# A change to a kernel

A Trainium2 kernel in raw Bass for eight cores. Each change is traced through the code before it is run; then its result is given, and at the end why.

## The inputs

From the reference program:

~~~python
D_MODEL = 1024
BATCH = 2
SEQ = 16384
DEPTH = 4
N_MIXERS = 2
N_A = (DEPTH + 1) // 2
N_B = DEPTH // 2
CONV_WIDTH = 31
CONV_INNER = D_MODEL
POOL_INNER = D_MODEL
POOL_WINDOWS = (2, 4, 8, 16)
POOL_GROUPS = len(POOL_WINDOWS)
POOL_GC = POOL_INNER // POOL_GROUPS
RMS_EPS = 1e-6
LN_EPS = 1e-5
def setup_inputs(seed: int = 0) -> dict:
    key = jax.random.key(seed)
    ks = jax.random.split(key, 16)
    D, EA, EB = D_MODEL, CONV_INNER, POOL_INNER
    nrm = jax.random.normal
    f32 = jnp.float32
    return {
        "x": nrm(ks[0], (BATCH, SEQ, D), f32),
        "norm_g": 1.0 + 0.05 * nrm(ks[1], (DEPTH, D), f32),
        "final_g": 1.0 + 0.05 * nrm(ks[2], (D,), f32),
        "conv_w_in": nrm(ks[3], (N_A, D, 3 * EA), f32) * D ** -0.5,
        "conv_dw": nrm(ks[4], (N_A, CONV_WIDTH, EA), f32) * CONV_WIDTH ** -0.5,
        "conv_dw_b": 0.02 * nrm(ks[5], (N_A, EA), f32),
        "conv_ln_g": 1.0 + 0.05 * nrm(ks[6], (N_A, EA), f32),
        "conv_ln_b": 0.02 * nrm(ks[7], (N_A, EA), f32),
        "conv_w_out": nrm(ks[8], (N_A, EA, D), f32) * EA ** -0.5,
        "pool_w_in": nrm(ks[9], (N_B, D, 2 * EB), f32) * D ** -0.5,
        "pool_w_grp": nrm(ks[10], (N_B, POOL_GROUPS, POOL_GC, POOL_GC), f32) * POOL_GC ** -0.5,
        "pool_b_grp": 0.02 * nrm(ks[11], (N_B, EB), f32),
        "pool_scale": 1.0 + 0.1 * nrm(ks[12], (N_B, EB), f32),
        "pool_w_out": nrm(ks[13], (N_B, EB, D), f32) * EB ** -0.5,
    }
~~~

## The kernel

This version passes the check below. Parts that the changes do not touch are left out, as marked.

~~~python
import numpy as np
import concourse.bass as bass
import concourse.mybir as mybir
from concourse.bass_utils import run_bass_kernel_spmd
from contextlib import ExitStack
F32 = mybir.dt.float32
BF16 = mybir.dt.bfloat16
ALU = mybir.AluOpType
AF = mybir.ActivationFunctionType
NCORES = 8
D = 1024
NQ = 8
SEQ = 16384
TOK_PER_CORE = 4096
HALO = 128
# ... lines 16 to 18 left out
NT = 3
P = 8
S = 176
TT = P * S
S0 = (0, 64, 128)
LEN = (64, 64, 48)
N = (512, 512, 384)
XOFF = (0, 4096, 8192)
# ... lines 27 to 29 left out
HC = 4
# ... lines 31 to 37 stand in the diff
P_BG = 72
# ... lines 39 to 47 left out
def w_fold(j, i):
    return 96 + 10 * j + i
NW = 116
def layer(g):
    return g // NLAY, g % NLAY, (g % NLAY) // 2
def is_conv(g):
    return (g % NLAY) % 2 == 0
def conv_no(g):
    return 2 * (g // NLAY) + (g % NLAY) // 2
RING = []
PLACE = {}
EVICT = {}
EVENTS = {}
def _ring(kind, *key):
    PLACE[(kind,) + key] = len(RING)
# ... lines 63 to 72 stand in the diff
            for c in range(3):
                for qq in range(2):
                    _ring("a", g, qq, c)
                    _ring("b", g, qq, c)
            for qq in range(2, NQ):
# ... lines 78 to 85 stand in the diff
                    _ring("u", g, h, b)
# ... lines 87 to 95 left out
def _piece(key, source, place):
    PIECE[key] = len(PIECES)
    PIECES.append((source, PLACE[place]))
def _make_pieces():
    for g in range(NG):
        j = layer(g)[2]
        if is_conv(g):
# ... lines 103 to 112 stand in the diff
        for e in range(NQ):
            _piece((g, "Z", e), ("w", w_conv(j, 16 + e) if is_conv(g) else w_pool(j, e)), ("z", g, 2, e))
# ... lines 115 to 119 left out
def hn_no(g, c):
    return 8 * (3 * g + c)
def build_program():
    nc = bass.Bass("TRN2", target_bir_lowering=False, dynamic_dma_scratch_size=8192)
    x_d = nc.dram_tensor("x", [128, NT, 8 * TT], F32, kind="ExternalInput").ap()
    w_d = nc.dram_tensor("w", [NW, 128, 1024], F32, kind="ExternalInput").ap()
# ... lines 126 to 136 stand in the diff
            return es.enter_context(nc.sbuf_tensor(name, shape, dt))
        def sem(name):
            return es.enter_context(nc.semaphore(name))
        x_sb = [sb(f"x{c}", [128, NQ, N[c]], F32) for c in range(3)]
        slot = [sb(f"slot{i}", [128, NQ, 512], BF16) for i in range(4)]
        vreg = sb("vreg", [128, 8 * TT], BF16)
        u_sb = [sb(f"u{i}", [128, P, US], BF16) for i in range(2)]
        uph = [sb(f"uph{i}", [128, 8, US], BF16) for i in range(2)]
        vph = [sb(f"vph{i}", [128, 8, S], BF16) for i in range(2)]
        sqph = sb("sqph", [128, 8, S], BF16)
# ... lines 147 to 159 stand in the diff
        prm = sb("prm_sb", [128, NPRM], F32)
        PM = sb("PM", [128, 13, 128], BF16)
        ones = sb("ones", [128, 128], BF16)
        epsr = sb("epsr", [128, 1], F32)
        zero1 = sb("zero1", [128, 1], F32)
        bs = sb("bs", [128, 16], F32)
        ps = [es.enter_context(nc.psum_tensor(f"ps{i}", [128, 512], F32)) for i in range(8)]
        v_ch = vreg[:].rearrange("r (q p s) -> r q p s", q=NQ, p=P)
        uT = vreg[:].rearrange("r (b c) -> r b c", b=NB)
# ... lines 169 to 181 stand in the diff
        d_u = [sem(f"d_u{i}") for i in range(2)]
        d_uph = [sem(f"d_uph{i}") for i in range(2)]
        d_vw = [sem(f"d_vw{i}") for i in range(2)]
        d_v = [sem(f"d_v{i}") for i in range(8)]
        d_band = [sem(f"d_band{i}") for i in range(2)]
        d_prev = [sem(f"d_prev{j}") for j in range(2)]
        d_st = [sem(f"d_st{i}") for i in range(4)]
# ... lines 189 to 193 left out
        def sz(g, c):
# ... lines 195 to 208 stand in the diff
            def free_bank(kind, *key):
                n = PLACE[(kind,) + key]
                if n >= 4:
                    kind, count = RING[n - 4]
                    q.wait_ge(evict_sem[kind], count)
                return ps[n % 4]
            def weights(*key):
                n = PIECE[key]
                q.wait_ge(d_w[n % NS], 16 * (n // NS + 1))
            def wslot(*key):
                return PIECE[key] % NS
# ... lines 220 to 258 left out
            def stat(g, e):
# ... lines 260 to 265 left out
                for gr in range(8):
                    first, end = e == 0 and gr == 0, e == NQ - 1 and gr == 7
                    q.matmul(out=ps[7][:, 0:S], lhsT=PM[:, 12, :], rhs=vph[e % 2][:, gr, :], start=first, stop=end,
                             skip_group_check=True)
# ... lines 270 to 289 stand in the diff
                o, w = free_bank("z", g, c, e), wslot(g, "Z", e)
                for k in range(NQ):
                    mm = q.matmul(out=o[:, 0:N[c]], lhsT=wr[:, w, k * 128:k * 128 + 128], rhs=hn(g, c)[:, k, :],
# ... lines 293 to 307 left out
            def pool(g, c, e):
# ... lines 309 to 319 left out
                for i in range(LEN[c] // 16):
# ... lines 321 to 326 left out
                    if left:
                        lt = uT[:, b - 1, :] if b else prevT[j][:, :]
                        mm = q.matmul(out=o, lhsT=lt[:, e * 128:e * 128 + 128], rhs=PM[:, 4 + e // 2, :],
                                      start=False, stop=True)
                mm.then_inc(m_pool, 1)
            def proj_o(g, c, e):
                if c == 0:
                    weights(g, "O", e)
                o, w = free_bank("o", g, c, e), wslot(g, "O", e)
# ... lines 336 to 342 stand in the diff
                mm.then_inc(m_p, 1)
            q.wait_ge(g_const, 1)
            for g in range(NG):
                t, L, j = layer(g)
                if is_conv(g):
# ... lines 348 to 358 left out
                    for e in range(2, NQ):
                        for c in range(3):
# ... lines 361 to 369 stand in the diff
                            proj_z(g, c, e)
# ... lines 371 to 393 left out
        def scalar_program(q):
            def square_x(t, L, c, e):
                n = rms_no(t, L, c)
                if e == 0 and n:
                    q.wait_ge(m_rms, n)
                if L == 0:
                    if e % 4 == 0:
                        q.wait_ge(d_x[c][e // 4], 16 * (t + 1))
                else:
                    q.wait_ge(v_x, 24 * (4 * t + L - 1) + 8 * c + e + 1)
                q.activation(out=sq[:, e, 0:N[c]], in_=x_sb[c][:, e, :], func=AF.Square).then_inc(a_sq, 1)
# ... lines 405 to 434 stand in the diff
                q.wait_ge(m_stat, n)
                q.activation(out=sqph[:], in_=vph[e % 2][:], func=AF.Square).then_inc(a_vsq, 1)
            def ln_root(g):
                n = conv_no(g)
                q.wait_ge(m_stat, 8 * n + 8)
                q.activation(out=s1[:], in_=ps[7][:, 0:S], func=AF.Square).then_inc(a_mu2, 1)
# ... lines 441 to 454 stand in the diff
                q.activation(out=uT[:, b, h * 512:h * 512 + 512], in_=bank("u", g, h, b)[:, :],
                             func=AF.Copy).then_inc(a_uT, 1)
            q.wait_ge(g_const, 1)
            q.wait_ge(d_prm, 16)
            for g in range(NG):
                t, L, j = layer(g)
                if L == 0:
# ... lines 462 to 465 left out
                    root(t, 0, 0)
# ... lines 467 to 472 stand in the diff
                            if L == 0 and c == 0:
                                root(t, 0, 1 + e)
                                if e == 0:
                                    for k in range(NQ):
                                        square_x(t, 0, 2, k)
# ... lines 478 to 486 stand in the diff
                            silu_z(g, c, e)
                            if c == 0 and e == 0:
                                square_v(g, 6)
                            if c == 0 and e == 1:
# ... lines 491 to 503 stand in the diff
                            copy_u(g, h, b)
# ... lines 505 to 516 left out
        def vector_program(q):
            def norm(g, c, ks=range(NQ)):
                t, L, _ = layer(g)
                n = rms_no(t, L, c)
                for k in ks:
# ... lines 522 to 529 stand in the diff
                n = rms_no(t, 4, c)
                for k in ks:
                    if k == 0:
                        q.wait_ge(a_r, n + 1)
# ... lines 534 to 538 left out
                    q.scalar_tensor_tensor(out=fst[:, k * N[c]:(k + 1) * N[c]], in0=x_sb[c][:, k, :],
                                           scalar=pcol(P_GAIN + 32 + k), in1=rr[n % 2][:, 0:N[c]],
                                           op0=ALU.mult, op1=ALU.mult).then_inc(v_fin, 1)
            def next_norm(t, L, c, ks):
                if L == 3:
                    final(t, c, ks)
# ... lines 545 to 567 stand in the diff
                    q.wait_ge(m_stat, 8 * n + e - 1)
                    q.wait_ge(d_vw[w], 16 * (4 * n + e // 2))
                for h in range(4):
# ... lines 571 to 573 left out
                    q.tensor_tensor(out=vph[w][:, 2 * h:2 * h + 2, :],
# ... lines 575 to 591 stand in the diff
                q.scalar_tensor_tensor(out=s2[:], in0=ps[7][:, S:2 * S], scalar=LN_EPS, in1=s1[:],
                                       op0=ALU.add, op1=ALU.subtract).then_inc(v_var, 1)
                q.wait_ge(a_lnr, n + 1)
# ... lines 595 to 619 stand in the diff
                q.wait_ge(a_sz, EVICT[("z", g, c, e)])
                q.scalar_tensor_tensor(out=sz(g, c)[:, e, :], in0=ps[4 + m % 3][:, 0:N[c]],
                                       scalar=bs[:, j * 8 + e:j * 8 + e + 1], in1=sz(g, c)[:, e, :],
                                       op0=ALU.add, op1=ALU.mult).then_inc(v_pg, 1)
# ... lines 624 to 635 stand in the diff
            q.tensor_tensor(out=bs[:], in0=prm[:, P_BG:P_BG + 16], in1=prm[:, P_SC:P_SC + 16],
                            op=ALU.mult).then_inc(v_bs, 1)
            q.wait_ge(v_bs, 1)
            q.wait_ge(g_const, 1)
            for g in range(NG):
                t, L, j = layer(g)
                if is_conv(g):
# ... lines 643 to 652 left out
                                norm(g, 2)
# ... lines 654 to 674 stand in the diff
                        for e in range(NQ):
# ... lines 676 to 688 left out
        def gpsimd_program(q):
            def load(*key):
                n = PIECE[key]
                (src, i), place = PIECES[n][0], None
                if n >= NS:
                    q.wait_ge(m_p, PIECES[n - NS][1] + 1)
                if src == "w":
                    piece = w_d[i]
                else:
                    j, i = i
                    if key[0] < NLAY:
                        for k in range(4):
                            q.wait_ge(d_st[k], 32 * (j + 1))
                    piece = wps[j, i].rearrange("r k c -> r (k c)")
                q.dma_start(out=wr[:, n % NS, :], in_=piece).then_inc(d_w[n % NS], 16)
            def build(n, e):
                w = e % 2
                if 8 * n + e >= 2:
                    q.wait_ge(m_conv, 4 * (8 * n + e - 1))
                q.wait_ge(d_band[w], 16 * (4 * n + e // 2 + 1))
                q.tensor_tensor(out=cw[w][:].rearrange("r g (c i) -> r g c i", i=P),
                                in0=band[w][:].rearrange("r (g i) -> r g i", i=P).unsqueeze(2)
                                .to_broadcast([128, 8 * NJ, 16, P]),
# ... lines 712 to 798 stand in the diff
                    q.wait_ge(v_fin, 24 * (t - 1) + 8 * c + 4 * i + 4)
                h = 4 * N[c]
                q.dma_start(out=x_sb[c][:, 4 * i:4 * i + 4, :].rearrange("r k n -> r (k n)"),
                            in_=x_d[:, t, XOFF[c] + i * h:XOFF[c] + i * h + h]).then_inc(d_x[c][i], 16)
# ... lines 803 to 810 left out
                q.dma_start(out=band[e % 2][:], in_=band_d[n % 2, e]).then_inc(d_band[e % 2], 16)
# ... lines 812 to 817 stand in the diff
                n, w = conv_no(g), e % 2
                q.wait_ge(d_u[w], 16 * (4 * n + e // 2 + 1))
# ... lines 820 to 826 left out
            def v_in(g, e):
# ... lines 828 to 837 left out
                q.dma_start(out=v_ch[:, e, :, :].rearrange("r p s -> r (p s)"),
                            in_=vd[e].rearrange("g (c p) s -> (g c) (p s)", p=P)).then_inc(d_v[e], 16)
            def ln_rows(g):
# ... lines 841 to 853 stand in the diff
                            in_=stage[:, (8 * j + k) % 4, :, :]).then_inc(d_st[k % 4], 16)
            q.dma_start(out=prm[:], in_=prm_d[:]).then_inc(d_prm, 16)
# ... lines 856 to 858 left out
            load_band(0, 1)
# ... lines 860 to 866 stand in the diff
                    n = conv_no(g)
# ... lines 868 to 875 left out
                    u_in(g, 1)
                    for e in range(2, NQ):
                        load_band(n, e)
                        u_out(g, e)
# ... lines 880 to 888 stand in the diff
                    v_in(g, 7)
# ... lines 890 to 895 stand in the diff
                    q.wait_ge(m_pool, 24 * (n - 1) + 8)
                    q.wait_ge(a_uT, 22 * n)
# ... lines 898 to 928 left out
def _prep_core_inputs(c, x, common):
    b, s0 = c // 4, (c % 4) * TOK_PER_CORE
    xc = np.zeros((NT * TT, D), np.float32)
    start = s0 == 0
    if start:
# ... lines 934 to 943 stand in the diff
    pm = np.zeros((128, 13, 128), np.float32)
    tt = np.arange(128)
    for gi, w in enumerate(WINDOWS):
# ... lines 947 to 951 left out
        for kind, m in ((0, band / w - eye), (1, (dprev < w).astype(np.float32) / w), (2, band / cnt[None, :] - eye)):
# ... lines 953 to 962 left out
def kernel(x, norm_g, final_g, conv_w_in, conv_dw, conv_dw_b, conv_ln_g, conv_ln_b, conv_w_out,
# ... lines 964 to 966 left out
    for l in range(4):
# ... lines 968 to 974 stand in the diff
# ... lines 975 to 980 left out
        for p in range(P):
            for i in range(NJ):
                for p2 in range(P):
# ... lines 984 to 990 stand in the diff
        pout = np.asarray(pool_w_out[j], np.float32)
# ... lines 992 to 1008 left out
    out = np.empty((2, SEQ, D), np.float32)
# ... lines 1010 to 1018 stand in the diff
~~~

## The check

Each version is built for the chip and then run in the instruction-level simulator with its race detector on. The run must end, and the outputs must be finite and agree with the reference within bounds. A version can fail by a data race, a semaphore race, a deadlock, NaN or inf, wrong values, a read of memory that it has not written, or a refusal by the build. The simulator fills memory that was never written with NaN and refuses most reads of bytes that still belong to an earlier tile.

## Change 1, to the kernel above

~~~diff
--- before.py
+++ after.py
@@ -31,7 +31,7 @@
 US = S + HC
 NLAY = 4
 NG = NLAY * NT
-NS = 14
+NS = 16
 P_GAIN = 0
 P_LNG = 40
 P_LNB = 56
@@ -63,10 +63,9 @@
     EVENTS[kind] = EVENTS.get(kind, 0) + 1
     EVICT[(kind,) + key] = EVENTS[kind]
     RING.append((kind, EVENTS[kind]))
-def _fold(j):
-    for k in range(8):
-        for h in range(2):
-            _ring("fold", j, k, h)
+FOLD = {}
+for _i in range(16):
+    FOLD.setdefault((4 + (_i >= 9), (_i // 3 if _i < 9 else (_i - 9) // 3)), []).append((_i // 2, _i % 2))
 def _make_ring():
     for g in range(NG):
         if is_conv(g):
@@ -78,8 +77,9 @@
                 for c in range(3):
                     _ring("a", g, qq, c)
                     _ring("b", g, qq, c)
-                if g == 0 and qq in (3, 5):
-                    _fold((qq - 3) // 2)
+                    if g in (0, 2):
+                        for k, h in FOLD.get((qq, c), ()):
+                            _ring("fold", g // 2, k, h)
         else:
             for h in range(2):
                 for b in range(NB):
@@ -103,10 +103,9 @@
             for qq in range(NQ):
                 for part in range(2):
                     _piece((g, "A", qq, part), ("w", w_conv(j, 2 * qq + part)), ("ab"[part], g, qq, 2))
-                if g == 0 and qq in (3, 5):
-                    f = (qq - 3) // 2
+                if g in (0, 2) and qq == 3:
                     for i in range(10):
-                        _piece((g, "F", f, i), ("w", w_fold(f, i)), ("fold", f, 7, 1))
+                        _piece((g, "F", i), ("w", w_fold(j, i)), ("fold", j, 7, 1))
         else:
             for i in range(8):
                 _piece((g, "U", i), ("p", (j, i)), ("u", g, i // 4, NB - 1))
@@ -126,11 +125,11 @@
     band_d = nc.dram_tensor("band", [2, 8, 128, 8 * NJ * 8], F32, kind="ExternalInput").ap()
     prm_d = nc.dram_tensor("prm", [128, NPRM], F32, kind="ExternalInput").ap()
     pm_d = nc.dram_tensor("pm", [128, 13 * 128], F32, kind="ExternalInput").ap()
-    scr_d = nc.dram_tensor("scr", [128, 2048], F32, kind="ExternalInput").ap()
+    scr_d = nc.dram_tensor("scr", [2, 128, 1024], F32, kind="ExternalInput").ap()
     out_d = nc.dram_tensor("out", [128, NT, 8 * TT], F32, kind="ExternalOutput").ap()
     ud = nc.dram_tensor("ud", [8, 8, 128, US], BF16, kind="Internal").ap()
     vd = nc.dram_tensor("vd", [8, 8, 128, S], BF16, kind="Internal").ap()
-    lnd = nc.dram_tensor("lnd", [2, 8, S], F32, kind="Internal").ap()
+    lnd = nc.dram_tensor("lnd", [2 * TT], F32, kind="Internal").ap()
     wps = nc.dram_tensor("wps", [2, 8, 128, 2, 512], BF16, kind="Internal").ap()
     with ExitStack() as es:
         def sb(name, shape, dt):
@@ -147,13 +146,12 @@
         cw = [sb(f"cw{i}", [128, 8 * NJ, 128], BF16) for i in range(2)]
         wr = sb("wr", [128, NS, 1024], BF16)
         sq = sb("sq", [128, NQ, 512], BF16)
-        tmp = [sb(f"tmp{i}", [128, 512], F32) for i in range(3)]
-        lnl = sb("lnl", [128, 512], F32)
+        tmp = [sb(f"tmp{i}", [128, 2, 512], F32) for i in range(2)]
         rr = [sb(f"rr{i}", [128, 512], F32) for i in range(2)]
         s1 = sb("s1", [128, S], F32)
         s2 = sb("s2", [128, S], F32)
         rst = sb("rst", [128, 2, S], F32)
-        rb = sb("rb", [128, 2 * TT], F32)
+        rb = [sb(f"rb{c}", [128, 2, N[c]], F32) for c in range(3)]
         band = [sb(f"band{i}", [128, 8 * NJ * 8], F32) for i in range(2)]
         hist = [sb(f"hist{j}", [128, NQ, P, HC], BF16) for j in range(2)]
         prevT = [sb(f"prevT{j}", [128, D], BF16) for j in range(2)]
@@ -169,13 +167,15 @@
         fst = vreg[:].bitcast(F32)[:, 0:4096]
         stage = slot[3][:].rearrange("r k n -> r (k n)").rearrange("r (i h c) -> r i h c", i=4, h=2)
         m_rms, m_p, m_conv, m_stat, m_pool = map(sem, ("m_rms", "m_p", "m_conv", "m_stat", "m_pool"))
-        a_sq, a_lg, a_r, a_tanh, a_sz, a_uT, a_vsq, a_mu2, a_lnl, a_lnr, a_y = map(
-            sem, ("a_sq", "a_lg", "a_r", "a_tanh", "a_sz", "a_uT", "a_vsq", "a_mu2", "a_lnl", "a_lnr", "a_y"))
+        a_sq, a_lg, a_r, a_tanh, a_sz, a_uT, a_vsq, a_mu2, a_lnl, a_lnr, a_y, a_hi, a_ho = map(
+            sem, ("a_sq", "a_lg", "a_r", "a_tanh", "a_sz", "a_uT", "a_vsq", "a_mu2", "a_lnl", "a_lnr", "a_y", "a_hi", "a_ho"))
         v_bs, v_hn, v_fin, v_u, v_ph, v_fold, v_var, v_nmr, v_n1, v_n2, v_gate, v_pg, v_add, v_x = map(
             sem, ("v_bs", "v_hn", "v_fin", "v_u", "v_ph", "v_fold", "v_var", "v_nmr", "v_n1", "v_n2", "v_gate", "v_pg",
                   "v_add", "v_x"))
         g_const, g_cw = map(sem, ("g_const", "g_cw"))
-        d_prm, d_pm, d_sc, d_lnw, d_ln = map(sem, ("d_prm", "d_pm", "d_sc", "d_lnw", "d_ln"))
+        d_prm, d_pm, d_sc = map(sem, ("d_prm", "d_pm", "d_sc"))
+        d_lnw = [sem(f"d_lnw{c}") for c in range(3)]
+        d_ln = [sem(f"d_ln{c}") for c in range(3)]
         d_w = [sem(f"d_w{i}") for i in range(NS)]
         d_x = [[sem(f"d_x{c}_{i}") for i in range(2)] for c in range(3)]
         d_o = [sem(f"d_o{c}") for c in range(3)]
@@ -195,14 +195,18 @@
             return slot[(2 * g + c + 3) % 4][:, :, 0:N[c]]
         def ph(ap, c):
             return ap.rearrange("r (p s) -> r p s", p=P)
+        def phases(ap):
+            return ap.rearrange("r (s p) -> r p s", p=P)
         def intime(ap):
-            return ap.rearrange("r (s p) -> r p s", p=P)
-        def across(ap):
             return ap.rearrange("r (p s) -> r s p", p=P)
+        def half(n):
+            return tmp[n // 2 % 2][:, n % 2, :]
         def vv(e, c):
             return v_ch[:, e, :, S0[c]:S0[c] + LEN[c]]
-        def rrow(i, c):
-            return rb[:, i * TT:(i + 1) * TT].rearrange("r (p s) -> r p s", p=P)[:, :, S0[c]:S0[c] + LEN[c]]
+        def vv2(e, c):
+            return v_ch[:, e:e + 2, :, S0[c]:S0[c] + LEN[c]]
+        def row2(i, c):
+            return rb[c][:, i, :].rearrange("r (p s) -> r p s", p=P).unsqueeze(1).to_broadcast([128, 2, P, LEN[c]])
         def bank(kind, *key):
             return ps[PLACE[(kind,) + key] % 4]
         def tensor_program(q):
@@ -270,20 +274,19 @@
                     mm = q.matmul(out=ps[7][:, S:2 * S], lhsT=PM[:, 12, :], rhs=sqph[:, gr, :], start=False, stop=end,
                                   skip_group_check=True)
                 mm.then_inc(m_stat, 1)
-            def fold(j):
-                for i in range(10):
-                    weights(0, "F", j, i)
-                for k in range(8):
-                    for h in range(2):
-                        o = free_bank("fold", j, k, h)
-                        for gi in (2 * h, 2 * h + 1):
-                            for kk in range(2):
-                                mm = q.matmul(out=o[:, (gi % 2) * 256:(gi % 2) * 256 + 256],
-                                              lhsT=wr[:, wslot(0, "F", j, 2 * gi + kk), k * 128:k * 128 + 128],
-                                              rhs=wr[:, wslot(0, "F", j, 8 + gi // 2),
-                                                     (gi % 2) * 512 + kk * 256:(gi % 2) * 512 + kk * 256 + 256],
-                                              start=(kk == 0), stop=(kk == 1))
-                        mm.then_inc(m_p, 1)
+            def fold(j, k, h):
+                if k == 0 and h == 0:
+                    for i in range(10):
+                        weights(2 * j, "F", i)
+                o = free_bank("fold", j, k, h)
+                for gi in (2 * h, 2 * h + 1):
+                    for kk in range(2):
+                        mm = q.matmul(out=o[:, (gi % 2) * 256:(gi % 2) * 256 + 256],
+                                      lhsT=wr[:, wslot(2 * j, "F", 2 * gi + kk), k * 128:k * 128 + 128],
+                                      rhs=wr[:, wslot(2 * j, "F", 8 + gi // 2),
+                                             (gi % 2) * 512 + kk * 256:(gi % 2) * 512 + kk * 256 + 256],
+                                      start=(kk == 0), stop=(kk == 1))
+                mm.then_inc(m_p, 1)
             def proj_z(g, c, e):
                 if c == 0:
                     weights(g, "Z", e)
@@ -336,7 +339,10 @@
                 n = conv_no(g) if is_conv(g) else conv_no(g - 1)
                 for k in range(NQ):
                     if e == 0:
-                        q.wait_ge(v_gate if is_conv(g) else v_pg, 24 * n + 8 * c + k + 1)
+                        if is_conv(g):
+                            q.wait_ge(v_gate, 12 * n + 4 * c + k // 2 + 1)
+                        else:
+                            q.wait_ge(v_pg, 24 * n + 8 * c + k + 1)
                     rhs = vv(k, c) if is_conv(g) else sz(g, c)[:, k, :]
                     mm = q.matmul(out=o[:, 0:N[c]], lhsT=wr[:, w, k * 128:k * 128 + 128], rhs=rhs,
                                   start=(k == 0), stop=(k == NQ - 1))
@@ -361,9 +367,10 @@
                             proj_ab(g, e, c)
                             if c == 1 and e >= 3:
                                 stat(g, e - 3)
+                            if g in (0, 2):
+                                for k, h in FOLD.get((e, c), ()):
+                                    fold(j, k, h)
                         conv(g, e - 2)
-                        if g == 0 and e in (3, 5):
-                            fold((e - 3) // 2)
                     conv(g, 6)
                     for c in range(3):
                         for e in range(NQ):
@@ -405,30 +412,42 @@
             def root(t, L, c):
                 n = rms_no(t, L, c)
                 q.wait_ge(m_rms, n + 1)
-                q.activation(out=lnl[:, 0:N[c]], in_=ps[7][:, 0:N[c]], func=AF.Ln, bias=epsr[:, 0:1],
-                             scale=1.0).then_inc(a_lg, 1)
-                q.wait_ge(a_lg, n + 1)
                 if n >= 2:
                     tt, ll = divmod((n - 2) // 3, 5)
                     if ll == 4:
                         q.wait_ge(v_fin, 24 * tt + 8 * ((n - 2) % 3) + 8)
                     else:
                         q.wait_ge(v_hn, hn_no(4 * tt + ll, (n - 2) % 3) + 8)
-                q.activation(out=rr[n % 2][:, 0:N[c]], in_=lnl[:, 0:N[c]], func=AF.Exp, bias=zero1[:, 0:1],
-                             scale=-0.5).then_inc(a_r, 1)
+                r = rr[n % 2][:, 0:N[c]]
+                q.activation(out=r, in_=ps[7][:, 0:N[c]], func=AF.Ln, bias=epsr[:, 0:1], scale=1.0).then_inc(a_lg, 1)
+                q.wait_ge(a_lg, n + 1)
+                q.activation(out=r, in_=r, func=AF.Exp, bias=zero1[:, 0:1], scale=-0.5).then_inc(a_r, 1)
             def tanh_b(g, e, c):
                 n = EVICT[("b", g, e, c)]
                 q.wait_ge(m_p, PLACE[("b", g, e, c)] + 1)
-                if n > 3:
-                    q.wait_ge(v_u, n - 3)
-                q.activation(out=tmp[n % 3][:, 0:N[c]], in_=bank("b", g, e, c)[:, 0:N[c]], func=AF.Tanh,
+                if n > 4:
+                    q.wait_ge(v_u, n - 4)
+                q.activation(out=ph(half(n)[:, 0:N[c]], c), in_=phases(bank("b", g, e, c)[:, 0:N[c]]), func=AF.Tanh,
                              scale=0.5).then_inc(a_tanh, 1)
+            def history_in(g, e):
+                n, w, j = conv_no(g), e % 2, layer(g)[2]
+                if 4 * n + e // 2:
+                    q.wait_ge(d_u[w], 16 * (4 * n + e // 2))
+                    q.wait_ge(a_ho, max(8 * n + e - 1, 0) if 8 * n + e >= 2 else 0)
+                q.activation(out=u_sb[w][:, :, 0:HC], in_=hist[j][:, e, :, :], func=AF.Copy).then_inc(a_hi, 1)
+            def history_out(g, e):
+                w, j = e % 2, layer(g)[2]
+                q.wait_ge(v_u, EVICT[("a", g, e, 2)])
+                q.activation(out=hist[j][:, e, :, :], in_=u_sb[w][:, :, S:S + HC], func=AF.Copy).then_inc(a_ho, 1)
             def silu_z(g, c, e):
-                if g == 0 and c == 0 and e == 0:
+                if g in (0, 2) and c == 0 and e == 0:
                     for i in range(4):
-                        q.wait_ge(d_st[i], 64)
+                        q.wait_ge(d_st[i], 32 * (g // 2 + 1))
                 q.wait_ge(m_p, PLACE[("z", g, c, e)] + 1)
-                q.activation(out=sz(g, c)[:, e, :], in_=bank("z", g, c, e)[:, 0:N[c]], func=AF.Silu).then_inc(a_sz, 1)
+                o, z = sz(g, c)[:, e, :], bank("z", g, c, e)[:, 0:N[c]]
+                if is_conv(g):
+                    o, z = ph(o, c), phases(z)
+                q.activation(out=o, in_=z, func=AF.Silu).then_inc(a_sz, 1)
             def square_v(g, e):
                 n = 8 * conv_no(g) + e
                 q.wait_ge(v_ph, 4 * n + 4)
@@ -441,14 +460,15 @@
                 q.wait_ge(v_var, n + 1)
                 q.activation(out=s1[:], in_=s2[:], func=AF.Ln, bias=zero1[:, 0:1], scale=1.0).then_inc(a_lnl, 1)
                 q.wait_ge(a_lnl, n + 1)
-                q.wait_ge(d_lnw, 16 * n)
+                for c in range(3):
+                    q.wait_ge(d_lnw[c], 16 * n)
                 q.activation(out=rst[:, 0, :], in_=s1[:], func=AF.Exp, bias=zero1[:, 0:1],
                              scale=-0.5).then_inc(a_lnr, 1)
             def silu_v(g, c, e):
                 j = layer(g)[2]
-                n = 24 * conv_no(g) + 8 * c + e
-                q.wait_ge(v_n2, n + 1)
-                q.activation(out=vv(e, c), in_=ph(tmp[n % 3][:, 0:N[c]], c), func=AF.Silu,
+                m = 12 * conv_no(g) + 4 * c + e // 2
+                q.wait_ge(v_n2, m + 1)
+                q.activation(out=vv(e, c), in_=ph(tmp[m % 2][:, e % 2, 0:N[c]], c), func=AF.Silu,
                              bias=pcol(P_LNB + j * 8 + e), scale=pcol(P_LNG + j * 8 + e)).then_inc(a_y, 1)
             def copy_u(g, h, b):
                 q.wait_ge(m_p, PLACE[("u", g, h, b)] + 1)
@@ -467,6 +487,8 @@
                     for e in range(NQ):
                         square_x(t, 0, 1, e)
                 if is_conv(g):
+                    history_in(g, 0)
+                    history_in(g, 1)
                     for c in range(3):
                         for e in range(2):
                             tanh_b(g, e, c)
@@ -478,9 +500,16 @@
                             elif c == 0 and e == 0:
                                 root(t, L, 2)
                     for e in range(2, NQ):
+                        if e == 2:
+                            history_out(g, 0)
                         for c in range(3):
+                            if c == 1:
+                                history_out(g, e - 1)
+                            if c == 0:
+                                history_in(g, e)
                             tanh_b(g, e, c)
                         square_v(g, e - 2)
+                    history_out(g, 7)
                     ys = [(c, e) for c in range(3) for e in range(NQ)]
                     for c in range(3):
                         for e in range(NQ):
@@ -491,13 +520,16 @@
                                 square_v(g, 7)
                             if c == 0 and e == 3:
                                 ln_root(g)
-                            if 8 * c + e >= 12:
-                                silu_v(g, *ys[8 * c + e - 12])
-                    for i in range(12, 16):
-                        silu_v(g, *ys[i])
-                    for e in range(NQ):
-                        silu_v(g, 2, e)
+                            if 8 * c + e >= 11:
+                                silu_v(g, *ys[8 * c + e - 11])
+                    silu_v(g, 1, 5)
+                    for e in range(0, NQ, 2):
                         square_x(t, L + 1, 0, e)
+                        square_x(t, L + 1, 0, e + 1)
+                        silu_v(g, *ys[14 + e])
+                        silu_v(g, *ys[15 + e])
+                    silu_v(g, 2, 6)
+                    silu_v(g, 2, 7)
                 else:
                     for h in range(2):
                         for b in range(NB):
@@ -522,8 +554,6 @@
                     if k == 0:
                         q.wait_ge(a_r, n + 1)
                     o, xk, r = hn(g, c)[:, k, :], x_sb[c][:, k, :], rr[n % 2][:, 0:N[c]]
-                    if L % 2:
-                        o, xk, r = o.rearrange("r (s p) -> r s p", p=P), across(xk), across(r)
                     q.scalar_tensor_tensor(out=o, in0=xk, scalar=pcol(P_GAIN + L * 8 + k),
                                            in1=r, op0=ALU.mult, op1=ALU.mult).then_inc(v_hn, 1)
             def final(t, c, ks=range(NQ)):
@@ -545,23 +575,15 @@
                 else:
                     norm(4 * t + L + 1, c, ks)
             def make_u(g, e, c):
-                j = layer(g)[2]
-                n, w, m = EVICT[("b", g, e, c)], e % 2, 4 * conv_no(g) + e // 2
-                if c == 0:
-                    if m:
-                        q.wait_ge(d_u[w], 16 * m)
-                    hj = hist[j][:, e, :, :]
-                    q.scalar_tensor_tensor(out=u_sb[w][:, :, 0:HC], in0=hj, scalar=1.0, in1=hj, op0=ALU.mult,
-                                           op1=ALU.max)
+                n, w, m = EVICT[("b", g, e, c)], e % 2, 8 * conv_no(g) + e
+                if c == 0 and m >= 2:
+                    q.wait_ge(d_u[w], 16 * (m // 2))
+                    q.wait_ge(a_ho, m - 1)
                 q.wait_ge(a_tanh, n)
                 q.scalar_tensor_tensor(out=u_sb[w][:, :, HC + S0[c]:HC + S0[c] + LEN[c]],
-                                       in0=ph(tmp[n % 3][:, 0:N[c]], c), scalar=1.0,
-                                       in1=ph(bank("a", g, e, c)[:, 0:N[c]], c), op0=ALU.add,
+                                       in0=ph(half(n)[:, 0:N[c]], c), scalar=1.0,
+                                       in1=phases(bank("a", g, e, c)[:, 0:N[c]]), op0=ALU.add,
                                        op1=ALU.mult).then_inc(v_u, 1)
-                if c == 2:
-                    q.wait_ge(v_u, n)
-                    ue = u_sb[w][:, :, S:S + HC]
-                    q.scalar_tensor_tensor(out=hist[j][:, e, :, :], in0=ue, scalar=1.0, in1=ue, op0=ALU.mult, op1=ALU.max)
             def evict_v(g, e):
                 j, n, w = layer(g)[2], conv_no(g), e % 2
                 if 8 * n + e >= 2:
@@ -575,17 +597,14 @@
                                     in0=ps[4 + m % 3][:, 0:2 * S].rearrange("r (g s) -> r g s", g=2),
                                     in1=prm[:, c0:c0 + 2].unsqueeze(2).to_broadcast([128, 2, S]),
                                     op=ALU.add).then_inc(v_ph, 1)
-            def evict_fold(j):
-                if j == 0:
-                    q.wait_ge(d_sc, 16)
-                for k in range(8):
-                    if 8 * j + k >= 4:
-                        q.wait_ge(d_st[k % 4], 16 * ((8 * j + k) // 4))
-                    for h in range(2):
-                        q.wait_ge(m_p, PLACE[("fold", j, k, h)] + 1)
-                        q.tensor_tensor(out=stage[:, (8 * j + k) % 4, h, :], in0=bank("fold", j, k, h)[:, :],
-                                        in1=rb[:, j * 1024 + h * 512:j * 1024 + h * 512 + 512],
-                                        op=ALU.mult).then_inc(v_fold, 1)
+            def evict_fold(j, k, h):
+                if k == 0 and h == 0:
+                    q.wait_ge(d_sc, 16 * (j + 1))
+                if h == 0 and 8 * j + k >= 4:
+                    q.wait_ge(d_st[k % 4], 16 * ((8 * j + k) // 4))
+                q.wait_ge(m_p, PLACE[("fold", j, k, h)] + 1)
+                q.tensor_tensor(out=stage[:, k % 4, h, :], in0=bank("fold", j, k, h)[:, :],
+                                in1=rb[0][:, h, :], op=ALU.mult).then_inc(v_fold, 1)
             def ln_var(g):
                 n = conv_no(g)
                 q.wait_ge(a_mu2, n + 1)
@@ -595,25 +614,25 @@
                 q.scalar_tensor_tensor(out=rst[:, 1, :], in0=ps[7][:, 0:S], scalar=-1.0, in1=rst[:, 0, :],
                                        op0=ALU.mult, op1=ALU.mult).then_inc(v_nmr, 1)
             def shift(g, c, e):
-                n = 24 * conv_no(g) + 8 * c + e
-                if c == 0 and e == 0:
-                    q.wait_ge(d_ln, 16 * (conv_no(g) + 1))
+                m = 12 * conv_no(g) + 4 * c + e // 2
+                if e == 0:
+                    q.wait_ge(d_ln[c], 16 * (conv_no(g) + 1))
                 if c == 0:
                     q.wait_ge(d_v[e], 16 * (conv_no(g) + 1))
-                if n >= 3:
-                    q.wait_ge(a_y, n - 2)
-                t3 = ph(tmp[n % 3][:, 0:N[c]], c)
-                q.scalar_tensor_tensor(out=t3, in0=vv(e, c), scalar=1.0, in1=rrow(0, c), op0=ALU.mult,
-                                       op1=ALU.mult).then_inc(v_n1, 1)
-                q.wait_ge(v_n1, n + 1)
-                q.scalar_tensor_tensor(out=t3, in0=t3, scalar=1.0, in1=rrow(1, c), op0=ALU.mult,
-                                       op1=ALU.add).then_inc(v_n2, 1)
+                    q.wait_ge(d_v[e + 1], 16 * (conv_no(g) + 1))
+                if m >= 2:
+                    q.wait_ge(a_y, 2 * (m - 1))
+                t4 = tmp[m % 2][:, :, 0:N[c]].rearrange("r e (p s) -> r e p s", p=P)
+                q.tensor_tensor(out=t4, in0=vv2(e, c), in1=row2(0, c), op=ALU.mult).then_inc(v_n1, 1)
+                q.wait_ge(v_n1, m + 1)
+                q.tensor_tensor(out=t4, in0=t4, in1=row2(1, c), op=ALU.add).then_inc(v_n2, 1)
             def gate(g, c, e):
-                n = 24 * conv_no(g) + 8 * c + e
-                q.wait_ge(a_y, n + 1)
-                q.wait_ge(a_sz, EVICT[("z", g, c, e)])
-                q.scalar_tensor_tensor(out=vv(e, c), in0=vv(e, c), scalar=1.0, in1=ph(sz(g, c)[:, e, :], c),
-                                       op0=ALU.mult, op1=ALU.mult).then_inc(v_gate, 1)
+                m = 12 * conv_no(g) + 4 * c + e // 2
+                q.wait_ge(a_y, 2 * m + 2)
+                q.wait_ge(a_sz, EVICT[("z", g, c, e + 1)])
+                q.tensor_tensor(out=vv2(e, c), in0=vv2(e, c),
+                                in1=sz(g, c)[:, e:e + 2, :].rearrange("r e (p s) -> r e p s", p=P),
+                                op=ALU.mult).then_inc(v_gate, 1)
             def pool_gate(g, c, e):
                 j, m = layer(g)[2], 24 * conv_no(g - 1) + 8 * c + e
                 q.wait_ge(m_pool, m + 1)
@@ -624,12 +643,16 @@
             def add(g, c, e):
                 q.wait_ge(m_p, PLACE[("o", g, c, e)] + 1)
                 o = bank("o", g, c, e)[:, 0:N[c]]
-                ins = q.tensor_tensor(out=ph(x_sb[c][:, e, :], c), in0=ph(x_sb[c][:, e, :], c),
-                                      in1=ph(o, c) if is_conv(g) else intime(o), op=ALU.add)
+                xe = x_sb[c][:, e, :]
+                if is_conv(g):
+                    xt = xe.rearrange("r (s p) -> r s p", p=P)
+                    ins = q.tensor_tensor(out=xt, in0=xt, in1=intime(o), op=ALU.add)
+                else:
+                    ins = q.tensor_tensor(out=xe, in0=xe, in1=o, op=ALU.add)
                 if g < NLAY and c == 0:
                     ins.then_inc(v_add, 1)
                     q.wait_ge(v_add, 8 * g + e + 1)
-                    xh = ph(x_sb[0][:, e, :], 0)[:, :, 0:HALO // P]
+                    xh = x_sb[0][:, e, 0:HALO]
                     ins = q.tensor_scalar(out=xh, in0=xh, scalar1=pcol(P_MASK), scalar2=None, op0=ALU.mult)
                 ins.then_inc(v_x, 1)
             q.wait_ge(d_prm, 16)
@@ -654,21 +677,22 @@
                     for e in range(2, NQ):
                         for c in range(3):
                             make_u(g, e, c)
+                            if g in (0, 2):
+                                for k, h in FOLD.get((e, c), ()):
+                                    evict_fold(j, k, h)
                         evict_v(g, e - 2)
-                        if g == 0 and e in (3, 5):
-                            evict_fold((e - 3) // 2)
                     evict_v(g, 6)
                     evict_v(g, 7)
                     ln_var(g)
-                    order = [(c, e) for c in range(3) for e in range(NQ)]
-                    for i, (c, e) in enumerate(order):
+                    units = [(c, e) for c in range(3) for e in range(0, NQ, 2)]
+                    for i, (c, e) in enumerate(units):
+                        if 7 <= i < 11:
+                            add(g, 0, 2 * (i - 7))
+                            add(g, 0, 2 * (i - 7) + 1)
                         shift(g, c, e)
                         if i:
-                            gate(g, *order[i - 1])
-                        if c == 2 and e:
-                            add(g, 0, e - 1)
-                    gate(g, 2, 7)
-                    add(g, 0, 7)
+                            gate(g, *units[i - 1])
+                    gate(g, 2, 6)
                 else:
                     norm(g, 2)
                     for c in range(3):
@@ -712,87 +736,77 @@
                                 in1=prm[:, P_DELTA:P_DELTA + 128].rearrange("r (c i) -> r c i", i=P).unsqueeze(1)
                                 .to_broadcast([128, 8 * NJ, 16, P]),
                                 op=ALU.mult).then_inc(g_cw, 1)
+            def load_ab(g, e):
+                load(g, "A", e, 0)
+                load(g, "A", e, 1)
             for e in range(4):
-                for part in range(2):
-                    load(0, "A", e, part)
+                load_ab(0, e)
             q.memset(ones[:], 1.0 / D)
             q.memset(epsr[:], RMS_EPS)
             q.memset(zero1[:], 0.0)
             for j in range(2):
                 q.memset(hist[j][:], 0.0)
             q.memset(s1[:], 0.0).then_inc(g_const, 1)
-            for i in range(NS - 8):
-                load(0, "F", 0, i)
             q.dma_start(out=PM[:].rearrange("r a b -> r (a b)"), in_=pm_d[:]).then_inc(d_pm, 16)
             q.wait_ge(d_prm, 16)
-            build(0, 0)
-            build(0, 1)
             for g in range(NG):
                 t, L, j = layer(g)
                 more = g + 1 < NG
                 if is_conv(g):
                     n = conv_no(g)
-                    if g == 0:
-                        for i in range(NS - 8, 10):
-                            load(0, "F", 0, i)
-                        for part in range(2):
-                            load(0, "A", 4, part)
+                    if g in (0, 2):
+                        for i in range(8):
+                            load(g, "F", i)
+                        if g == 0:
+                            q.wait_ge(v_hn, 8)
+                            build(0, 0)
+                        load(g, "F", 8)
+                        load(g, "F", 9)
+                        if g == 0:
+                            q.wait_ge(v_hn, 24)
+                            build(0, 1)
+                        load_ab(g, 4)
+                        load_ab(g, 5)
                         build(n, 2)
-                        for part in range(2):
-                            load(0, "A", 5, part)
+                        load_ab(g, 6)
                         build(n, 3)
-                        for i in range(10):
-                            load(0, "F", 1, i)
-                        for part in range(2):
-                            load(0, "A", 6, part)
                         build(n, 4)
-                        for part in range(2):
-                            load(0, "A", 7, part)
+                        load_ab(g, 7)
+                        for e in range(NQ):
+                            load(g, "Z", e)
                         build(n, 5)
-                        for e in range(NQ):
-                            load(0, "Z", e)
-                        for e in range(2):
-                            load(0, "O", e)
-                        for i in range(2):
-                            load(0, "O", 2 + i)
+                        for e in range(4):
+                            load(g, "O", e)
                         build(n, 6)
-                        for i in range(2):
-                            load(0, "O", 4 + i)
+                        load(g, "O", 4)
+                        load(g, "O", 5)
                         build(n, 7)
+                        load(g, "O", 6)
+                        load(g, "O", 7)
                     else:
-                        for e in range(3, NQ):
-                            for part in range(2):
-                                load(g, "A", e, part)
-                        load(g, "Z", 0)
-                        load(g, "Z", 1)
+                        for e in range(4, NQ):
+                            load_ab(g, e)
+                        for e in range(4):
+                            load(g, "Z", e)
                         for e in range(2, NQ):
-                            for i in (2 * e - 2, 2 * e - 1):
+                            for i in (2 * e, 2 * e + 1):
                                 load(g, "ZO"[i // 8], i % 8)
                             build(n, e)
-                    load(g, "O", 6)
-                    load(g, "O", 7)
-                    for i in range(6):
+                    for i in range(8):
                         load(g + 1, "U", i)
-                    for i in range(6, 8):
-                        load(g + 1, "U", i)
-                    for e in range(6):
+                    for e in range(NQ):
                         load(g + 1, "Z", e)
                 else:
                     n = conv_no(g - 1) + 1
                     if more:
+                        q.wait_ge(v_hn, hn_no(g, 2) + 8)
                         build(n, 0)
-                    for e in range(6, 8):
-                        load(g, "Z", e)
-                    for e in range(2):
+                        build(n, 1)
+                    for e in range(NQ):
                         load(g, "O", e)
                     if more:
-                        build(n, 1)
-                    for e in range(2, 8):
-                        load(g, "O", e)
-                    if more:
-                        for e in range(3):
-                            for part in range(2):
-                                load(g + 1, "A", e, part)
+                        for e in range(4):
+                            load_ab(g + 1, e)
         def sync_program(q):
             def load_x(t, c, i):
                 if t:
@@ -812,6 +826,7 @@
             def u_out(g, e):
                 w = e % 2
                 q.wait_ge(v_u, EVICT[("a", g, e, 2)])
+                q.wait_ge(a_hi, 8 * conv_no(g) + e + 1)
                 q.dma_start(out=ud[e].rearrange("g (c p) s -> (g c) (p s)", p=P),
                             in_=u_sb[w][:].rearrange("r p s -> r (p s)")).then_inc(d_u[w], 16)
             def u_in(g, e):
@@ -841,13 +856,21 @@
                 n = conv_no(g)
                 q.wait_ge(v_nmr, n + 1)
                 q.wait_ge(a_lnr, n + 1)
-                q.dma_start(out=lnd.rearrange("i p s -> p i s"), in_=rst[0:8, :, :]).then_inc(d_lnw, 16)
-                q.wait_ge(d_lnw, 16 * (n + 1))
-                if n:
-                    q.wait_ge(v_n2, 24 * n)
-                else:
-                    q.wait_ge(v_fold, 32)
-                q.dma_start(out=rb[:], in_=lnd.rearrange("i p s -> (i p s)").partition_broadcast(128)).then_inc(d_ln, 16)
+                off = [2 * P * S0[c] for c in range(3)]
+                for c in range(3):
+                    q.dma_start(out=lnd[off[c]:off[c] + 2 * N[c]].rearrange("(i p s) -> p i s", i=2, p=P),
+                                in_=rst[0:8, :, S0[c]:S0[c] + LEN[c]]).then_inc(d_lnw[c], 16)
+                q.wait_ge(v_n2, 12 * n)
+                if n < 2:
+                    q.wait_ge(v_fold, 16 * (n + 1))
+                for c in range(3):
+                    q.wait_ge(d_lnw[c], 16 * (n + 1))
+                    q.dma_start(out=rb[c][:].rearrange("r i n -> r (i n)"),
+                                in_=lnd[off[c]:off[c] + 2 * N[c]].partition_broadcast(128)).then_inc(d_ln[c], 16)
+            def scale_rows(j):
+                if j:
+                    q.wait_ge(v_n2, 12)
+                q.dma_start(out=rb[0][:].rearrange("r i n -> r (i n)"), in_=scr_d[j]).then_inc(d_sc, 16)
             def fold_out(j, k):
                 q.wait_ge(v_fold, 2 * (8 * j + k) + 2)
                 q.dma_start(out=wps[j, k // 2::4, :, k % 2, :].rearrange("h r c -> r h c"),
@@ -860,7 +883,7 @@
             for c in range(1, 3):
                 for i in range(2):
                     load_x(0, c, i)
-            q.dma_start(out=rb[:, 0:2048], in_=scr_d[:]).then_inc(d_sc, 16)
+            scale_rows(0)
             for g in range(NG):
                 t, L, j = layer(g)
                 if is_conv(g):
@@ -880,9 +903,9 @@
                         u_in(g, e)
                         v_out(g, e - 2)
                         v_in(g, e - 2)
-                        if g == 0 and e in (3, 5):
-                            for k in range(8):
-                                fold_out((e - 3) // 2, k)
+                        if g in (0, 2) and e in (4, 5):
+                            for k in range(4 * e - 16, 4 * e - 12):
+                                fold_out(j, k)
                     v_out(g, 6)
                     v_in(g, 6)
                     v_out(g, 7)
@@ -890,6 +913,8 @@
                     ln_rows(g)
                 else:
                     n = conv_no(g - 1) + 1
+                    if g == 1:
+                        scale_rows(1)
                     if g + 1 < NG:
                         load_band(n, 0)
                         load_band(n, 1)
@@ -934,10 +959,10 @@
         xc[HALO:] = x[b, 0:TOK_PER_CORE]
     else:
         xc[:] = x[b, s0 - HALO:s0 + TOK_PER_CORE]
-    x6 = xc.reshape(NT, S, P, NQ, 128)
+    x6 = xc.reshape(NT, TT, NQ, 128)
     xl = np.zeros((128, NT, 8 * TT), np.float32)
     for i in range(3):
-        part = x6[:, S0[i]:S0[i] + LEN[i]].transpose(4, 0, 3, 2, 1)
+        part = x6[:, P * S0[i]:P * S0[i] + N[i]].transpose(3, 0, 2, 1)
         xl[:, :, XOFF[i]:XOFF[i] + 8 * N[i]] = part.reshape(128, NT, -1)
     prm = common["prm"].copy()
     prm[:, P_MASK] = 0.0 if start else 1.0
@@ -968,7 +993,7 @@
         prm[:, P_GAIN + l * 8:P_GAIN + l * 8 + 8] = _pq(norm_g[l])
     prm[:, P_GAIN + 32:P_GAIN + 40] = _pq(final_g)
     band = np.zeros((2, 8, 128, 8, NJ, 8), np.float32)
-    scr = np.zeros((128, 2048), np.float32)
+    scr = np.zeros((2, 128, 1024), np.float32)
     w = np.zeros((NW, 128, 1024), np.float32)
     for j in range(2):
         prm[:, P_LNG + j * 8:P_LNG + j * 8 + 8] = _pq(conv_ln_g[j])
@@ -984,7 +1009,7 @@
                     lag = 8 * i + p2 - p
                     if 0 <= lag <= 30:
                         band[j, :, p::P, :, i, p2] = dw[30 - lag].transpose(0, 2, 1)
-        scr[:, j * 1024:j * 1024 + 1024] = np.asarray(pool_scale[j], np.float32)[None, :]
+        scr[j] = np.asarray(pool_scale[j], np.float32)[None, :]
         cin = np.asarray(conv_w_in[j], np.float32)
         cout = np.asarray(conv_w_out[j], np.float32)
         pin = np.asarray(pool_w_in[j], np.float32)
@@ -1010,9 +1035,9 @@
     for c in range(NCORES):
         b, s0 = c // 4, (c % 4) * TOK_PER_CORE
         oc = np.asarray(res.results[c]["out"], np.float32)
-        full = np.empty((NT, S, P, NQ, 128), np.float32)
+        full = np.empty((NT, TT, NQ, 128), np.float32)
         for k in range(3):
-            part = oc[:, :, XOFF[k]:XOFF[k] + 8 * N[k]].reshape(128, NT, NQ, P, LEN[k])
-            full[:, S0[k]:S0[k] + LEN[k]] = part.transpose(1, 4, 3, 2, 0)
+            part = oc[:, :, XOFF[k]:XOFF[k] + 8 * N[k]].reshape(128, NT, NQ, N[k])
+            full[:, P * S0[k]:P * S0[k] + N[k]] = part.transpose(1, 3, 2, 0)
         out[b, s0:s0 + TOK_PER_CORE] = full.reshape(NT * TT, D)[HALO:]
     return out
~~~

### Trace

Step 1. Hunks in order.
- `NS` goes 14 to 16: `wr` and `d_w` grow.
- `_fold` becomes the table `FOLD`: 16 fold units spread over (e, c), in g 0 and g 2. Pieces "F" are queued after qq 3.
- `scr_d` becomes [2,128,1024]; `lnd` becomes 1-D.
- `tmp` becomes two tiles of two halves, `lnl` goes, `rb` is split by chunk.
- New semaphores: `a_hi`, `a_ho`, `d_lnw[c]`, `d_ln[c]`.
- New views: `phases`, `half`, `vv2`, `row2`; `intime` takes the pattern of the removed `across`.
- `fold(j,k,h)` does one unit; `proj_o` counts `v_gate` by pairs.
- `root` computes Ln into `rr`; `tanh_b` uses four halves; history copies move to ScalarE; `silu_z` writes phase order; `silu_v` is rescheduled.
- VectorE: `norm` and `make_u` are simplified, `evict_fold` is interleaved, `shift` and `gate` go in pairs, `add` and the mask use time order, with a new unit loop.
- GpSimd load and build order changes.
- Sync: `a_hi` wait, `ln_rows` per chunk, `scale_rows`, `fold_out` at e 4 and 5.
- Host layouts become time order.

Step 2. Space. `wr` grows by 4096 bytes, `tmp` goes 6144 to 8192, `lnl` drops 2048, and `rb` stays at 2·4·(512+512+384) = 11264. The net growth is 4096. In the sum, x 45056, slots 32768, vreg 22528, u and uph 11520, vph and sqph 8448, cw 20480 (taking NJ = 5), wr 32768, sq 8192, tmp 8192, rr 4096, s1/s2/rst 2816, rb 11264, band 2560, hist 1024, prevT 4096, PM 3328 and the small ones 328 give 219464. `prm` is extra, 4·`NPRM`, and `NPRM` is in left-out lines. Against about 221,000 (229376 − 8192) this leaves about 1,500 bytes, or about 380 columns. The visible uses suggest about 361 columns, so it probably fits; the unseen constant prevents closing it exactly.

Step 3. Layout. Does time order carry through? Host x is (NT, NQ, N) by chunk in time order; `phases` turns bank columns (s p) into p, s for `tanh_b`, `make_u` and conv `silu_z`. In conv `add`, `xt` is (s p) and `intime(o)` reads (p s) as s p, so indices agree. The halo is `x_sb[0][:, e, 0:HALO]`, the first 128 tokens. The output is unpacked by the inverse transpose. Values agree.

Step 4. `tmp` halves. For n = 1, 2, 3, 4, `half(n)` gives tmp0[1], tmp1[0], tmp1[1], tmp0[0]; n = 5 returns to tmp0[1] and waits `v_u` ≥ 1. That is the right reader. In the pairs, m = 2 reuses `tmp[0]` and waits `a_y` ≥ 2, the two silus of m = 0. `v_n2` is m + 1 on both sides.

Step 5. History. For e = 2, ScalarE does `history_out(g, 0)`, then `history_in(g, 2)`, waiting `d_u[0]` ≥ 16(4n+1) and `a_ho` ≥ 8n+1. `make_u` at e = 2 waits the same. The write of `hist[j][:, 0]` follows `v_u` of (0, 2), which waited on `a_tanh`, issued behind `history_in(g, 0)`. `u_out` waits `a_hi` ≥ 8n+e+1. Bytes and counts are ordered.

Step 6. `ln_rows`. Offsets 0, 1024, 2048 with lengths 1024, 1024, 768 fill 2816 = 2·TT. For n < 2, `ln_rows` overwrites `rb[0]` only after `v_fold` ≥ 16(n+1); `scale_rows(1)` waits `v_n2` ≥ 12. `d_lnw[c]` guards `rst`. Operands of `shift` are SBUF patterns with at most three free dimensions, as in the GpSimd `build` form. Nothing is open here.

Step 7. Unit loop. At i = 7, `add(g,0,0)` needs gates 0 to 3, whose last is issued at i = 4. On ScalarE, silu_z index 23 follows ys[11], unit 5, already shifted. `square_x` 0 and 1 then come before ys[14], unit 7, whose shift follows those adds. The two queues interleave without a cycle in the printed lines.

Step 8. Fold schedule. `FOLD` gives i = 0..2 to (4,0), 3..5 to (4,1), 6..8 to (4,2), 9..11 to (5,0), 12..14 to (5,1), 15 to (5,2), with (k, h) = (i // 2, i % 2). So (4,2) holds k = 3 h = 0, k = 3 h = 1 and k = 4 h = 0. `stage[:, k % 4, h, :]` has four slots; k = 4 reuses slot 0. Who frees slot 0 before it?

Step 9. The wait is `if h == 0 and 8 * j + k >= 4: q.wait_ge(d_st[k % 4], 16 * ((8 * j + k) // 4))`. For g = 0, j = 0, k = 4 this is `d_st[0]` ≥ 16. The only incrementer is `fold_out(0, 0)`.
On the sync queue at e = 4 the order is `load_band(n, 4)`, `u_out(g, 4)`, `u_in(g, 4)`, `v_out(g, 2)`, `v_in(g, 2)`, and only then `fold_out(j, k)` for k = 0..3.
`v_out(g, 2)` sends `vph[0]` for e = 2 to `vd`. Its body is left out, but those bytes come from `evict_v(g, 2)`, which increments `v_ph`.

Step 10. Where is `evict_v(g, 2)` on VectorE? The loop reads `for c in range(3): make_u(g, e, c)`, then the `evict_fold` calls of (e, c), and after the c loop `evict_v(g, e - 2)`. At e = 4, `evict_v(g, 2)` stands behind `evict_fold(0, 4, 0)`. The Trainium skill states in its PSUM page that VectorE queues are strict FIFO, so it cannot overtake the blocked fold.
VectorE waits for `d_st[0]`; sync waits in `v_out(g, 2)` for `v_ph`; `v_ph` waits behind VectorE's own wait. The cycle closes on every schedule.

Step 11. Is there a way out? At e = 3 sync issues no `fold_out`, since the test is `e in (4, 5)`. In the version before, `evict_v(g, e - 2)` preceded `evict_fold`, so the same sync order was satisfiable. If the unseen `v_out` did not wait for `v_ph`, it would read `vph` unordered against `evict_v`, which the passing kernel cannot have done. The cycle stands.

Step 12. Earlier places. Loads follow the piece order A0 to A3, F0 to F9, A4; F8 is n = 16 and waits only for the first A piece. `build(0, 0)` waits `v_hn` ≥ 8, reached without `cw`. `root` now frees `ps[7]` after the `v_hn` of n − 2; the left-out tensor waits prevent a full check, but nothing printed makes a cycle there before the fold.

Step 13. Weighing. The fold cycle is certain in the first convolution layer, at e = 4, c = 2. The unseen `NPRM` is a lesser risk at build. The forecast is that VectorE and the sync queue stop for ever, with `d_st[0]` at 0.

Verdict before the run: it deadlocks (chance of passing: 5 in 100).

### Result

The version deadlocked.

~~~text
DeadlockException: Deadlock detected!
simulate(): machine quiescent with 5 timeline(s) still parked — deadlock:
  Core 0: PE waits for DVE, DVE waits for SP, SP waits for PE.
  Core 0: PE is stuck at I-591 (EventSemaphore, just before kernel.py:259): v_ph (Sem122) is 8 and must be >= 9. DVE I-17838 (TensorTensor, kernel.py:596) would add 1, but comes 6 instructions after I-17832, where DVE is stuck; 183 more instructions would add to it.
  Core 0: DVE is stuck at I-17832 (EventSemaphore, just before kernel.py:606): d_st0 (Sem186) is 0 and must be >= 16. SP I-21729 (DMACopy, kernel.py:876) would add 16, but comes 7 instructions after I-21722, where SP is stuck; 3 more instructions would add to it.
  Core 0: SP is stuck at I-21722 (EventSemaphore, just before kernel.py:837): m_conv (Sem102) is 11 and must be >= 12. PE I-601 (Matmult, kernel.py:259) would add 1, but comes 10 instructions after I-591, where PE is stuck; 180 more instructions would add to it.
  Core 0: PL is stuck at I-20805 (EventSemaphore, just before kernel.py:733): m_conv (Sem102) is 11 and must be >= 12. PE I-601 (Matmult, kernel.py:259) would add 1, but comes 10 instructions after I-591, where PE is stuck; 180 more instructions would add to it.
  Core 0: ACT is stuck at I-14910 (EventSemaphore, just before kernel.py:455): v_ph (Sem122) is 8 and must be >= 12. DVE I-17838 (TensorTensor, kernel.py:596) would add 1, but comes 6 instructions after I-17832, where DVE is stuck; 183 more instructions would add to it.
~~~

## Trying a fix

Steps 8 to 11 found it: DVE's wait for d_st0 at 16 is that of k = 4. SP, however, stops already in the wait for m_conv at 12 (likely `u_in(g, 4)`), since PE needs v_ph at 9. `fold_out` must therefore precede `u_in`.

~~~diff
--- before.py
+++ after.py
@@ -901,10 +901,10 @@
                         load_band(n, e)
                         u_out(g, e)
+                        if g in (0, 2) and e in (4, 5):
+                            for k in range(4 * e - 16, 4 * e - 12):
+                                fold_out(j, k)
                         u_in(g, e)
                         v_out(g, e - 2)
                         v_in(g, e - 2)
-                        if g in (0, 2) and e in (4, 5):
-                            for k in range(4 * e - 16, 4 * e - 12):
-                                fold_out(j, k)
                     v_out(g, 6)
                     v_in(g, 6)
~~~

At e = 4 the four stores need `v_fold` up to 8, which VectorE reaches before the wait of k = 4. At e = 5 they need 16, reached before `evict_v(g, 3)`. Neither needs `u_in` of the same e. For j = 1 the wait is 48, and the third store to slot 0 supplies it. Counts and space stay as they were. The remaining risk is a race or deadlock later in the layer that this one hid, in lines left out. Chance of passing: 80 in 100.

The patched version passed the check.

The passing run confirms the cure: the stores of k = 0 to 3 no longer wait behind the `m_conv` wait that needs the end of `conv(g, 2)`. They still follow `u_out(g, 4)`, which needs PE's projections, but those come before the blocked point. Naming `u_in(g, 4)` rested on its left-out body. The forecast's needs "up to 8" and "16" hold for j = 0 only; for j = 1 they are 24 and 32. The e = 5 stores moved too, which this fault did not require, so `u_in(g, 5)` now follows their waits. The patched version was not run on a chip.

## Why change 1 failed

VectorE is one in-order queue, as the PSUM skill page states, so an eviction issued behind a blocked fold cannot overtake it. Step 10 found that half, but it placed sync in `v_out(g, 2)`. Sync stops earlier, in front of a count that only the end of `conv(g, 2)` supplies. PE cannot finish that convolution until `evict_v(g, 2)` frees a bank. The cycle therefore has three members: VectorE waits for sync, sync for PE, and PE for VectorE.

Before the change, `conv(g, e - 2)` and `evict_v(g, e - 2)` preceded the folds of the same e on PE and VectorE, which protected the same sync order. A chip would hang too, since these are real semaphore waits (not run).

The trace in hindsight. The outcome and the VectorE half are right; one link of the cycle is wrong. Steps 8 to 10 decided it: k = 4 reuses slot 0, and `evict_v(g, 2)` sits behind its wait.

Step 10 is false in "sync waits in `v_out(g, 2)` for `v_ph`": sync never got there. Steps 9 to 11 inferred the wait from the left-out body of `v_out`, and passed over `u_in`, which stands before it on sync and whose body is mostly left out. A cycle through `v_out` alone was not run; the order of the patched version would break it too.

Step 2's doubt about `NPRM` is settled: the version built and ran. Its byte sum recounts to 219464. Step 9's "The only incrementer is `fold_out(0, 0)`" is too narrow: `fold_out(0, 4)` and the folds of j = 1 raise `d_st[0]` too, but all of them stand later on sync, so the step's use of it holds. The trace named no second fault, and the run of the patched version showed none.

To carry over. When work is interleaved earlier into an in-order engine queue ahead of an eviction, follow each new wait to its producer's queue, and check that nothing issued ahead of that producer, directly or through a third engine, needs the eviction now left behind.
